# A change to a kernel

A Trainium2 kernel in Tile for eight cores. Each change is traced through the code before it is run; then its result is given, and at the end why.

## The inputs

From the reference program:

~~~python
D_MODEL = 1024
BATCH = 1
SEQ = 512
DEPTH = 2
CTX_LEN = 256
GRID_W = 64
N_MIXERS = 2
N_LAYERS_A = (DEPTH + 1) // 2
N_LAYERS_B = DEPTH // 2
BRANCH_WIDTH = D_MODEL
DA_HEAD_DIM = 64
DA_HEADS = BRANCH_WIDTH // (2 * DA_HEAD_DIM)
DA_QK_WIDTH = DA_HEADS * 2 * DA_HEAD_DIM
DA_IN_WIDTH = 2 * DA_QK_WIDTH + 2 * BRANCH_WIDTH
GQ_HEAD_DIM = 128
GQ_HEADS = BRANCH_WIDTH // GQ_HEAD_DIM
GQ_KV_HEADS = 2
GQ_Q_WIDTH = GQ_HEADS * GQ_HEAD_DIM
GQ_KV_WIDTH = GQ_KV_HEADS * GQ_HEAD_DIM
GQ_IN_WIDTH = GQ_Q_WIDTH + 2 * GQ_KV_WIDTH + BRANCH_WIDTH
ROPE_THETA = 10000.0
Q_BLOCK = 128
NORM_EPS = 1e-6
kernel_name = "hybrid_diffattn_gqa_prefix_backbone"
_drawn_inputs = setup_float32
def setup_float32(seed: int = 0) -> dict:
    key = jax.random.key(0)
    ks = jax.random.split(key, 16)
    f32 = jnp.float32
    D = D_MODEL
    s_in = D ** -0.5
    return {
        "x": jax.random.normal(ks[0], (BATCH, SEQ, D), f32),
        "c": jax.random.normal(ks[1], (BATCH, D), f32),
        "ctx": jax.random.normal(ks[2], (BATCH, CTX_LEN, D), f32),
        "c_ctx": jax.random.normal(ks[3], (D,), f32),
        "ada_w": jax.random.normal(ks[4], (DEPTH, D, 3 * D), f32) * (0.5 * s_in),
        "ada_b": jax.random.normal(ks[5], (DEPTH, 3 * D), f32) * 0.01,
        "pre_g": 1.0 + 0.05 * jax.random.normal(ks[6], (DEPTH, D), f32),
        "post_g": 1.0 + 0.05 * jax.random.normal(ks[7], (DEPTH, D), f32),
        "w_out": jax.random.normal(ks[8], (DEPTH, BRANCH_WIDTH, D), f32) * (BRANCH_WIDTH ** -0.5),
        "a_w_in": jax.random.normal(ks[9], (N_LAYERS_A, D, DA_IN_WIDTH), f32) * s_in,
        "a_lambda": jax.random.normal(ks[10], (N_LAYERS_A, 4, DA_HEAD_DIM), f32) * 0.1,
        "a_subln_g": 1.0 + 0.05 * jax.random.normal(ks[11], (N_LAYERS_A, 2 * DA_HEAD_DIM), f32),
        "b_w_in": jax.random.normal(ks[12], (N_LAYERS_B, D, GQ_IN_WIDTH), f32) * s_in,
        "b_qk_g": 1.0 + 0.05 * jax.random.normal(ks[13], (N_LAYERS_B, 2, GQ_HEAD_DIM), f32),
    }
def setup_float32(seed=0):
    import zlib
    import numpy as np
    out = dict(_drawn_inputs(seed))
    spreads = {}
    factors = {'post_g': 2.771, 'a_subln_g': 3.446, 'b_qk_g': 8.0}
    for name, (base, spread) in spreads.items():
        noise = np.random.default_rng([zlib.crc32(name.encode()), seed]).standard_normal(out[name].shape)
        drawn = base * np.exp(spread * noise) if base else spread * noise
        out[name] = __import__('jax').numpy.asarray(drawn.astype(out[name].dtype))
    for name, factor in factors.items():
        out[name] = (out[name] * factor).astype(out[name].dtype)
    return out
def setup_inputs():
    return {k: jnp.asarray(v).astype(jnp.bfloat16) for k, v in setup_float32(0).items()}
~~~

## The kernel

This version passes the check below.

~~~python
import contextlib
import math
import numpy as np
import concourse.bass as bass
from concourse import mybir
BF = mybir.dt.bfloat16
FP = mybir.dt.float16
F32 = mybir.dt.float32
AF = mybir.ActivationFunctionType
OP = mybir.AluOpType
AX = mybir.AxisListType
EPS = 1e-6
CORES = ("core_a", "core_b", "hbm")
def input_shard_spec():
    return {"ada_w": (None, None, CORES), "x": (None, CORES, None), "ctx": (None, CORES, None)}
def _rot(width):
    half = width // 2
    m = np.zeros((128, 128), np.float32)
    for base in range(0, 128, width):
        for d in range(half):
            m[base + d, base + half + d] = -1.0
            m[base + half + d, base + d] = 1.0
    return m.T
def _tables(head_dim):
    tok = np.arange(512)
    rows, cols = tok // 64, tok % 64
    ad = head_dim // 2
    fr = 10000.0 ** (-np.arange(0, ad, 2, dtype=np.float32) / ad)
    ang = np.concatenate([rows[:, None] * fr, cols[:, None] * fr], -1)
    reps = 128 // ang.shape[1]
    return np.tile(np.cos(ang), (1, reps)).T, np.tile(np.sin(ang), (1, reps)).T
def kernel(tc, ins, outs):
    nc = tc.nc
    out = outs[0]
    V, A, G, PE, SY = nc.vector, nc.scalar, nc.gpsimd, nc.tensor, nc.sync
    groups = [list(range(8))]
    ident_np = np.eye(128, dtype=np.float16)
    cosA, sinA = _tables(64)
    byrow = (np.arange(128) % 32 < 16)[:, None]
    tabA_np = np.concatenate([_rot(64)] + [
        f for t in (cosA, sinA)
        for f in (np.where(byrow, t[:, ::64], 1.0), np.where(byrow, 1.0, t[:, :64]))], 1).astype(np.float16)
    cosB, sinB = _tables(128)
    tabB = np.zeros((8, 128, 192), np.float32)
    for r in range(8):
        tabB[r, :, 0:64] = cosB[:, 64 * r : 64 * r + 64]
        tabB[r, :, 64:96] = 1.0
        tabB[r, :, 96:160] = sinB[:, 64 * r : 64 * r + 64]
    pair_np = (np.arange(128)[:, None] % 64 == np.arange(128)[None, :] % 64).astype(np.float32)
    ident_d = nc.inline_tensor(ident_np, name="ident_d")
    tabA_d = nc.inline_tensor(tabA_np, name="taba_d")
    rotB_d = nc.inline_tensor(_rot(128).astype(np.float16), name="rotb_d")
    tabB_d = nc.inline_tensor(tabB.reshape(1024, 192).astype(np.float16), name="tabb_d")
    pair_d = nc.inline_tensor(pair_np, name="pair_d")
    with tc.sbuf_pool(name="sb", bufs=1) as sb, tc.psum_pool(name="ps", bufs=1) as psp:
        def T(shape, dt, name, **kw):
            return sb.tile(shape, dt, name=name, **kw)
        def PP(shape, dt=F32, name="pp"):
            return psp.tile(shape, dt, name=name, tag="pp", bufs=2)
        def PS(shape, dt=F32, name="pS"):
            return psp.tile(shape, dt, name=name, tag="pS", bufs=2)
        def PO(shape, dt=F32, name="po"):
            return psp.tile(shape, dt, name=name, tag="po", bufs=1)
        def PM(shape, dt=F32, name="pm"):
            return psp.tile(shape, dt, name=name, tag="pm", bufs=1)
        modall0 = T([128, 24, 2], F32, "modall0")
        modall1 = T([128, 24, 2], F32, "modall1")
        oall = T([128, 8, 96], FP, "oall")
        kall = T([128, 8, 192], FP, "kall")
        vall = T([128, 6, 256], FP, "vall")
        hX = [T([128, 4, 512], FP, f"hX{c}", tag=f"hX{c}") for c in range(2)]
        hC = T([128, 8, 256], FP, "hC", tag="hC")
        fin = [T([128, 8, 256], BF, f"fin{h}") for h in range(2)]
        c16 = T([16, 128], BF, "c16")
        ident = T([128, 128], FP, "ident")
        with tc.collective(
            replica_groups=groups,
            shared_outs=[modall0[:], modall1[:], oall[:], kall[:], vall[:], fin[0][:], fin[1][:], hX[0][:], hX[1][:], hC[:]],
            sems=10,
        ) as cc, contextlib.ExitStack() as es:
            es.enter_context(tc.manual_schedule())
            def bc(ap, shape):
                return ap.to_broadcast(shape)
            def exch(k, dst, src, acquire, **pat):
                n = cc.remote_dma_broadcast_einops(dst, src, remote_sem=cc.sems[k], **pat)
                cc.wait_inc(cc.sems[k], n, acquire=[acquire])
            aw = [T([128, 8, 384], BF, f"aw{l}") for l in range(2)]
            vrows = T([83, 128], BF, "vrows")
            lam_in = T([128, 2, 2, 64], BF, "lam_in")
            win = ins["a_w_in"].rearrange("o (k p) c -> p (o k) c", p=128)
            wb = ins["b_w_in"].rearrange("o (k p) c -> p (o k) c", p=128)
            wa = [T([128, 8, 128], BF, f"wa{s}", tag=f"wa{s}") for s in range(4)]
            tabA = T([128, 272], FP, "tabA")
            tabF = T([128, 2, 512], FP, "tabF", tag="t2c")
            xo = T([96, 1024], BF, "xo")
            wo = [T([128, 8, 1024], BF, "wo0"), None]
            wkv = T([128, 8, 512], BF, "wkv")
            rotB = T([128, 128], FP, "rotB")
            tabBs = T([128, 2, 96], FP, "tabBs")
            pairm = T([128, 128], F32, "pairm")
            wq = T([128, 8, 1024], BF, "wq")
            wz = T([128, 8, 1024], BF, "wz")
            identb = T([128, 128], BF, "identb")
            onesw = T([128, 512], BF, "onesw")
            ones = onesw[:, 0:128]
            onesh = T([128, 64], FP, "onesh")
            epsc = T([128, 1], F32, "epsc")
            lnc = T([128, 1], F32, "lnc")
            b40 = T([128, 1], F32, "b40")
            SY.dma_start(out=xo[0:64, :], in_=ins["x"][0])
            A.dma_start(out=c16[8:16, :], in_=ins["c_ctx"].rearrange("(k p) -> k p", p=128))
            SY.dma_start(out=c16[0:8, :], in_=ins["c"].rearrange("o (k p) -> (o k) p", p=128))
            V.memset(ident[:], 0.0)
            aw_src = ins["ada_w"][0].rearrange("(k p) m -> p k m", p=128)
            A.dma_start(out=aw[0][:, 0:4, :], in_=aw_src[:, 0:4, :])
            SY.dma_start(out=aw[0][:, 4:8, :], in_=aw_src[:, 4:8, :])
            A.preload_act_table_set("natural_log_exp_and_others")
            V.memset(onesw[:], 1.0)
            V.memset(epsc[:], EPS)
            V.memset(b40[:], 40.0)
            V.memset(lnc[:], -0.5 * math.log(128.0))
            G.affine_select(out=ident[:], in_=ident[:], compare_op=OP.not_equal, fill=1.0, base=0,
                            pattern=[[-1, 128]], channel_multiplier=1)
            pid = nc.sync.partition_id()
            G.dma_start(out=xo[64:96, :], in_=ins["ctx"][0])
            G.dma_start(out=vrows[0:48, :], in_=ins["ada_b"].rearrange("l (k p) -> (l k) p", p=128))
            G.dma_start(out=vrows[48:64, :], in_=ins["pre_g"].rearrange("l (k p) -> (l k) p", p=128))
            G.dma_start(out=vrows[64:80, :], in_=ins["post_g"].rearrange("l (k p) -> (l k) p", p=128))
            G.dma_start(out=vrows[80:82, :], in_=ins["b_qk_g"].rearrange("o l p -> (o l) p"))
            G.dma_start(out=vrows[82:83, :], in_=ins["a_subln_g"][:, :])
            def load_wa(s):
                SY.dma_start(out=wa[s][:], in_=win[:, :, bass.ds(pid * 128 + s * 1024, 128)])
            load_wa(1)
            SY.dma_start(out=tabA[:], in_=tabA_d[:])
            def warm(n, m):
                p = PO([128, 512], name="warm")
                for _ in range(n):
                    PE.matmul(p[:, 0 : m.shape[-1]], ones, m, start=True, stop=True)
            warm(9, onesw[:])
            sc = T([16, 128], FP, "sc")
            zc = T([16, 128], F32, "zcc")
            ssx = T([96, 1], F32, "ssx")
            rsx = T([96, 1], F32, "rsx")
            dgx = T([96, 96], FP, "dgx")
            junkv = T([96, 1024], BF, "junkv", tag="t2b")
            RX, RC_ = slice(0, 64), slice(64, 96)
            def rs_ln(r):
                A.activation(rsx[r, :], ssx[r, :], AF.Ln, scale=1.0 / 1024, bias=epsc[r, :])
            def rs_exp(r):
                A.activation(rsx[r, :], rsx[r, :], AF.Exp, scale=-0.5)
                V.tensor_scalar(dgx[r, r], ident[r, r], rsx[r, :], None, op0=OP.mult)
            V.scalar_tensor_tensor(junkv[RX, :], xo[RX, :], 1.0, xo[RX, :], op0=OP.mult, op1=OP.mult,
                                   accum_out=ssx[RX, :])
            V.tensor_scalar(zc[:], c16[:], -40.0, None, op0=OP.max)
            rs_ln(RX)
            A.activation(zc[:], zc[:], AF.Exp, scale=-1.0)
            rs_exp(RX)
            A.activation(zc[:], zc[:], AF.Ln, bias=1.0)
            A.activation(zc[:], zc[:], AF.Exp, scale=-1.0)
            ph = [PP([128, 4, 64], name="ph") for _ in range(2)]
            for k in range(8):
                PE.matmul(ph[k // 4][:, k % 4, :], xo[RX, k * 128 : k * 128 + 128], dgx[RX, RX], start=True, stop=True)
            hsx = [T([128, 4, 64], FP, f"hsx{c}") for c in range(2)]
            V.tensor_copy(hsx[0][:], ph[0][:])
            V.tensor_tensor(sc[:], zc[:], c16[:], op=OP.mult)
            pt = PM([128, 16], FP)
            warm(3, onesw[:])
            PE.transpose(pt[:], sc[:], ident[0:16, 0:16])
            scT = T([128, 2, 8], FP, "scT")
            V.tensor_copy(scT[:].rearrange("p a b -> p (a b)"), pt[:])
            V.tensor_copy(hsx[1][:], ph[1][:])
            warm(2, onesw[:])
            A.activation(junkv[RC_, :], xo[RC_, :], AF.Square, accum_out=ssx[RC_, :])
            hsc = T([128, 8, 32], FP, "hsc")
            def ada(l, p):
                for m in range(3):
                    for k in range(8):
                        PE.matmul(p[:, m, :], aw[l][:, k, m * 128 : m * 128 + 128], scT[:, :, k],
                                  start=(k == 0), stop=(k == 7))
            def ada_send(l, dst, p):
                loc = T([128, 3, 2], F32, f"modloc{l}")
                V.tensor_copy(loc[:], p[:])
                exch(l, dst[:].rearrange("p (r m) v -> p r (m v)", r=8), loc[:].rearrange("p m v -> p (m v)"),
                     dst[:], repeat="R p f -> S p R f")
                return loc
            def hx(sem, dst, src):
                exch(sem, dst, src, dst, repeat="R p k t -> S p k R t")
            hx(7, hX[0][:].rearrange("p k (r t) -> p k r t", r=8), hsx[0][:])
            pada0 = PM([128, 3, 2])
            ada(0, pada0)
            warm(3, onesw[:])
            rs_ln(RC_)
            rs_exp(RC_)
            loc0 = ada_send(0, modall0, pada0)
            V.tensor_copy(wa[0][0:1, 0, 0:1], loc0[0:1, 0, 0:1])
            load_wa(0)
            G.memset(onesh[:], 1.0)
            for i, f in enumerate((tabA[:, 128:200], tabA[:, 200:272])):
                G.tensor_tensor(tabF[:, i, :].rearrange("p (r c) -> p r c", r=8), bc(f[:, 0:8].unsqueeze(2), [128, 8, 64]),
                                bc(f[:, 8:72].unsqueeze(1), [128, 8, 64]), op=OP.mult)
                if i == 0:
                    hx(8, hX[1][:].rearrange("p k (r t) -> p k r t", r=8), hsx[1][:])
            V.tensor_copy(identb[:], ident[:])
            pv = PM([128, 83], BF)
            PE.transpose(pv[:], vrows[:], identb[0:83, 0:83])
            vT = T([128, 83], F32, "vT")
            V.tensor_copy(vT[:], pv[:])
            phc = PS([128, 8, 32], name="phc")
            for k in range(8):
                PE.matmul(phc[:, k, :], xo[64:96, k * 128 : k * 128 + 128], dgx[64:96, 64:96], start=True, stop=True)
            A.activation(hsc[:], phc[:], AF.Copy)
            hx(9, hC[:].rearrange("p k (r t) -> p k r t", r=8), hsc[:])
            for w_ in (2, 3):
                G.tensor_copy(wa[w_][0:1, 0, 0:1], hsc[0:1, 0, 0:1])
            load_wa(2)
            load_wa(3)
            G.dma_start(out=lam_in[:].rearrange("p a b c -> p (a b c)"),
                        in_=ins["a_lambda"].rearrange("o a b -> (o a b)").partition_broadcast(128))
            warm(2, onesw[:])
            SY.dma_start(out=aw[1][:], in_=ins["ada_w"][1].rearrange("(k p) m -> p k m", p=128))
            SY.dma_start(out=rotB[:], in_=rotB_d[:])
            SY.dma_start(out=tabBs[:].rearrange("p a b -> p (a b)"), in_=tabB_d[bass.ds(pid * 128, 128), :])
            SY.dma_start(out=pairm[:], in_=pair_d[:])
            SY.dma_start(out=wo[0][:], in_=ins["w_out"][0].rearrange("(k p) d -> p k d", p=128))
            SY.dma_start(out=wkv[:], in_=wb[:, :, 1024:1536])
            SY.dma_start(out=wq[:], in_=wb[:, :, 0:1024])
            def mods(l, src):
                m = T([128, 24, 2], F32, f"mod{l}")
                V.tensor_tensor(m[:], src[:], bc(vT[:, 24 * l : 24 * l + 24].unsqueeze(2), [128, 24, 2]), op=OP.add)
                s = T([128, 8, 2], F32, f"scl{l}")
                V.scalar_tensor_tensor(s[:], m[:, 8:16, :], 1.0,
                                       bc(vT[:, 48 + 8 * l : 56 + 8 * l].unsqueeze(2), [128, 8, 2]),
                                       op0=OP.add, op1=OP.mult)
                g = T([128, 8, 2], F32, f"gp{l}")
                G.tensor_tensor(g[:], m[:, 16:24, :], bc(vT[:, 64 + 8 * l : 72 + 8 * l].unsqueeze(2), [128, 8, 2]),
                                op=OP.mult)
                return m, s, g
            def spread(src, name):
                t = T([128, 8, 96], FP, name)
                G.tensor_copy(t[:, :, 0:64], bc(src[:, :, 0:1], [128, 8, 64]))
                G.tensor_copy(t[:, :, 64:96], bc(src[:, :, 1:2], [128, 8, 32]))
                return t
            mod0, scl0, gp0 = mods(0, modall0)
            G0 = spread(gp0, "G0")
            hT = T([128, 8, 768], FP, "hT", tag="big16")
            rotA, cA, sA = tabA[:, 0:128], tabF[:, 0, :], tabF[:, 1, :]
            def modul(k, v):
                src = hX[k // 4][:, k % 4, :] if v == 0 else hC[:, k, :]
                dst = hT[:, k, 0:512] if v == 0 else hT[:, k, 512:768]
                if k % 3 == 2:
                    A.activation(dst, src, AF.Identity, scale=scl0[:, k, v : v + 1], bias=mod0[:, k, v : v + 1])
                else:
                    V.tensor_scalar(dst, src, scl0[:, k, v : v + 1], mod0[:, k, v : v + 1], op0=OP.mult, op1=OP.add)
            def pj(s, lo, hi, p, ks):
                for k in ks:
                    PE.matmul(p[:], wa[s][:, k, :], hT[:, k, lo:hi], start=(k == 0), stop=(k == 7))
            pkx = PP([128, 512], name="pkx")
            pqx = PP([128, 512], name="pqx")
            for k in range(4):
                modul(k, 0)
                pj(1, 0, 512, pkx, (k,))
            for k in range(4, 8):
                modul(k, 0)
                pj(1, 0, 512, pkx, (k,))
            pxo = PS([128, 8, 96], BF, name="pxo")
            for k in range(8):
                PE.transpose(pxo[:, k, :], xo[:, k * 128 : k * 128 + 128], identb[0:96, 0:96])
            xoT = T([128, 8, 96], FP, "xoT")
            A.activation(xoT[:], pxo[:], AF.Copy)
            sqx = T([128, 8, 96], BF, "sqx")
            G.tensor_tensor(sqx[:], xoT[:], xoT[:], op=OP.mult)
            pj(0, 0, 512, pqx, range(8))
            kT = T([128, 768], FP, "kT")
            qT = T([128, 768], FP, "qT")
            def rope_a(dst, p, scl, nm):
                e = T([128, 512], FP, f"qe{nm}")
                A.activation(e[:], p[:], AF.Copy, scale=scl)
                a = T([128, 512], FP, f"qa{nm}")
                V.tensor_tensor(a[:], e[:], cA, op=OP.mult)
                return e, a
            def rope_b(dst, ea, nm):
                e, a = ea
                r = PM([128, 512])
                PE.matmul(r[:], rotA, e[:], start=True, stop=True)
                b = T([128, 512], FP, f"qb{nm}")
                V.tensor_tensor(b[:], r[:], sA, op=OP.mult)
                V.tensor_tensor(dst[:, 0:512], a[:], b[:], op=OP.add)
            for k in range(8):
                modul(k, 1)
            ka_ = rope_a(kT, pkx, 1.0, "k")
            pc = PO([128, 256], name="pkc")
            pj(1, 512, 768, pc, range(8))
            rope_b(kT, ka_, "k")
            qa_ = rope_a(qT, pqx, 0.125, "q")
            A.activation(kT[:, 512:768], pc[:], AF.Copy)
            pc = PS([128, 256], name="pqc")
            pj(0, 512, 768, pc, range(8))
            A.activation(qT[:, 512:768], pc[:], AF.Copy, scale=0.125)
            lpr = T([128, 2, 64], F32, "lpr")
            G.tensor_tensor(lpr[:], lam_in[:, :, 0, :], lam_in[:, :, 1, :], op=OP.mult)
            lsm = T([128, 2], F32, "lsm")
            nlam = T([128, 1], F32, "nlam")
            lam_init = 0.8 - 0.6 * math.exp(0.0)
            gsub = T([128, 1], F32, "gsub")
            def lam():
                V.tensor_reduce(lsm[:], lpr[:], axis=AX.X, op=OP.add)
                A.activation(lsm[:], lsm[:], AF.Exp)
                V.scalar_tensor_tensor(nlam[:], lsm[:, 1:2], -lam_init, lsm[:, 0:1], op0=OP.add, op1=OP.subtract)
                V.tensor_scalar(gsub[:], vT[:, 82:83], 1.0 - lam_init, None, op0=OP.mult)
            gz = T([128, 768], FP, "gz")
            vt = T([128, 6, 128], FP, "vt")
            osend = T([128, 8, 96], FP, "osend")
            prob, sps = {}, {}
            def vproj(t0, nt, p, i0=0):
                for t in range(nt):
                    for k in range(8):
                        PE.matmul(p[:, i0 + t, :], hT[:, k, (t0 + t) * 128 : (t0 + t + 1) * 128], wa[2][:, k, :],
                                  start=(k == 0), stop=(k == 7))
            zv = T([128, 768], FP, "zv")
            zs = [T([128, 512], F32, "zsx", tag="t2a"), T([128, 256], F32, "zsc", tag="t2b")]
            zg = T([128, 768], FP, "zg")
            def zev(p, lo, hi):
                V.tensor_scalar(zv[:, lo:hi], p, -40.0, None, op0=OP.max)
            def zact(lo, hi, part):
                t = zs[0][:, lo:hi] if lo < 512 else zs[1][:]
                if part == 0:
                    A.activation(t, zv[:, lo:hi], AF.Exp, scale=-1.0)
                elif part == 1:
                    A.activation(t, t, AF.Ln, bias=1.0)
                else:
                    A.activation(zg[:, lo:hi], t, AF.Exp, scale=-1.0)
                    G.tensor_tensor(gz[:, lo:hi], zv[:, lo:hi], zg[:, lo:hi], op=OP.mult)
            kc, kx = [4, 5], [0, 1, 2, 3, 4, 5]
            KS = {0: kx, 1: kx, 2: kx, 3: kx, 4: kc, 5: kc}
            mxs = {}
            def S(qt, s):
                nk = len(KS[qt])
                lo = KS[qt][0] * 128
                p = PS([128, nk * 128])
                for c0 in range(0, nk * 128, 512):
                    c1 = min(c0 + 512, nk * 128)
                    PE.matmul(p[:, c0:c1], qT[s * 64 : s * 64 + 64, qt * 128 : qt * 128 + 128],
                              kT[s * 64 : s * 64 + 64, lo + c0 : lo + c1], start=True, stop=True)
                sps[qt, s] = p
            def MX(qt, s):
                mx = T([128, 1], F32, "mx", bufs=8)
                V.tensor_reduce(mx[:], sps[qt, s][:], axis=AX.X, op=OP.max, negate=True)
                mxs[qt, s] = mx
            def EX(qt, s):
                nk = len(KS[qt])
                if qt == 2:
                    e = T([128, 768], FP, f"probx{s}", tag=f"hX{s}")
                else:
                    e = T([128, nk * 128], FP, "prob", bufs=4) if nk == 6 else T([128, 256], FP, "probc", bufs=4)
                dn = T([128, 1], F32, "dn", bufs=8)
                A.activation(e[:, 0 : nk * 128], sps[qt, s][:], AF.Exp, bias=mxs[qt, s][:], accum_out=dn[:])
                prob[qt, s] = (e, dn)
            def RC(qt, s):
                e, dn = prob[qt, s]
                rc = T([128, 1], F32, "rc", bufs=8)
                V.reciprocal(rc[:], dn[:])
                dg = T([128, 128], FP, "dg", bufs=8)
                if s == 0:
                    G.tensor_scalar(dg[:], ident[:], rc[:], None, op0=OP.mult)
                else:
                    G.tensor_scalar(dg[:], ident[:], rc[:], nlam[:], op0=OP.mult, op1=OP.mult)
                prob[qt, s] = (e, dg)
            ats = {}
            def TT(qt, wide=False):
                nk = len(KS[qt])
                at = T([128, 768], FP, "at", bufs=2)
                pcs = []
                pw_ = PS([128, 768], name="patw") if wide else None
                for j0 in range(0, nk, 4):
                    j1 = min(j0 + 4, nk)
                    p = pw_[:, j0 * 128 : j1 * 128] if wide else PP([128, (j1 - j0) * 128], name="pat")[:]
                    for j in range(j0, j1):
                        for s in range(2):
                            e, dg = prob[qt, s]
                            PE.matmul(p[:, (j - j0) * 128 : (j - j0 + 1) * 128], e[:, j * 128 : j * 128 + 128], dg[:],
                                      start=(s == 0), stop=(s == 1))
                    pcs.append((p, j0, j1))
                ats[qt] = (at, pcs)
            def TE(qt, swap=False):
                at, pcs = ats[qt]
                for p, j0, j1 in pcs:
                    if (j0 == 0) != swap:
                        V.tensor_copy(at[:, j0 * 128 : j1 * 128], p)
                    else:
                        A.activation(at[:, j0 * 128 : j1 * 128], p, AF.Copy)
            def PV(qt, po):
                at, _ = ats[qt]
                ks = KS[qt]
                for j in range(len(ks)):
                    PE.matmul(po, vt[:, ks[j], :], at[:, j * 128 : j * 128 + 128], start=(j == 0),
                              stop=(j == len(ks) - 1))
            tl = {}
            def tail_a(qt, n, po):
                sq = T([128, n * 128], BF, "sq0", bufs=2)
                A.activation(sq[:], po[:, 0 : n * 128], AF.Square)
                og = T([128, n * 128], FP, "og", bufs=2)
                V.scalar_tensor_tensor(og[:], po[:, 0 : n * 128], gsub[:], gz[:, qt * 128 : (qt + n) * 128],
                                       op0=OP.mult, op1=OP.mult)
                tl[qt] = sq, og, n
            def tail_b(qt):
                pm = PM([128, tl[qt][2] * 128])
                PE.matmul(pm[:], ones, tl[qt][0][:], start=True, stop=True)
                tl[qt] += (pm,)
            def tail_c(qt, eng):
                _, og, n, pm = tl[qt]
                rs = T([128, n * 128], F32, "rs0", bufs=2)
                A.activation(rs[:], pm[:], AF.Ln, scale=1.0 / 128, bias=epsc[:])
                rh = T([128, n * 128], FP, "rh0", bufs=2)
                A.activation(rh[:], rs[:], AF.Exp, scale=-0.5)
                if qt < 4:
                    dst = osend[:, 2 * qt : 2 * (qt + n), 0:64]
                    m = 2 * n
                else:
                    dst = osend[:, :, 64:96]
                    m = 8
                eng.tensor_tensor(dst, og[:].rearrange("p (a b) -> p a b", a=m),
                                  rh[:].rearrange("p (a b) -> p a b", a=m), op=OP.mult)
            def filler(po, n):
                for _ in range(n):
                    PE.matmul(po[:, 256:512], ones, onesw[:, 0:256], start=True, stop=True)
            def unit(qt, s):
                MX(qt, s)
                EX(qt, s)
            def rope_q():
                e, a = qa_
                r = PM([128, 512])
                PE.matmul(r[:], rotA, e[:], start=True, stop=True)
                return r, a
            rq, qa2 = rope_q()
            zc_p = PP([128, 256], name="pzc")
            pj(3, 512, 768, zc_p, range(0, 4))
            S(4, 0)
            S(4, 1)
            unit(4, 0)
            pj(3, 512, 768, zc_p, range(4, 8))
            zx_p = PP([128, 512], name="pzx")
            pj(3, 0, 256, zx_p[:, 0:256], range(0, 3))
            S(5, 0)
            unit(4, 1)
            S(5, 1)
            qb2 = T([128, 512], FP, "qbq")
            V.tensor_tensor(qb2[:], rq[:], sA, op=OP.mult)
            V.tensor_tensor(qT[:, 0:512], qa2[:], qb2[:], op=OP.add)
            pj(3, 0, 256, zx_p[:, 0:256], range(3, 8))
            unit(5, 0)
            S(0, 0)
            unit(5, 1)
            zev(zc_p[:], 512, 768)
            zact(512, 768, 0)
            zev(zx_p[:, 0:256], 0, 256)
            lam()
            S(0, 1)
            pj(3, 256, 512, zx_p[:, 256:512], range(8))
            zact(0, 256, 0)
            zact(512, 768, 1)
            zact(0, 256, 1)
            unit(0, 0)
            zact(512, 768, 2)
            RC(4, 0)
            RC(4, 1)
            RC(5, 0)
            RC(5, 1)
            pvx = PP([128, 4, 128], name="pvx")
            vproj(0, 2, pvx, 0)
            unit(0, 1)
            zev(zx_p[:, 256:512], 256, 512)
            S(1, 0)
            RC(0, 0)
            vproj(2, 2, pvx, 2)
            unit(1, 0)
            A.activation(vt[:, 0:4, :], pvx[:], AF.Copy)
            S(1, 1)
            RC(0, 1)
            TT(4)
            S(2, 0)
            unit(1, 1)
            pvc = PM([128, 2, 128], name="pvc")
            vproj(4, 2, pvc)
            zact(0, 256, 2)
            unit(2, 0)
            RC(1, 0)
            TE(4)
            S(2, 1)
            TT(5)
            A.activation(vt[:, 4:6, :], pvc[:], AF.Copy)
            TE(5, True)
            RC(1, 1)
            S(3, 0)
            unit(2, 1)
            RC(2, 0)
            TT(0)
            zact(256, 512, 0)
            po45 = PO([128, 512], name="po")
            PV(4, po45[:, 0:128])
            PV(5, po45[:, 128:256])
            unit(3, 0)
            S(3, 1)
            RC(2, 1)
            TE(0)
            pada = PM([128, 3, 2])
            ada(1, pada)
            zact(256, 512, 1)
            unit(3, 1)
            TT(1)
            ada_send(1, modall1, pada)
            RC(3, 0)
            zact(256, 512, 2)
            TE(1)
            po01 = PS([128, 512], name="po01")
            PV(0, po01[:, 0:128])
            psx = PM([128, 96])
            for k in range(8):
                PE.matmul(psx[:], ones, sqx[:, k, :], start=(k == 0), stop=(k == 7))
            TT(2, True)
            RC(3, 1)
            sxx = T([128, 96], F32, "sxx")
            tail_a(4, 2, po45)
            PV(1, po01[:, 128:256])
            TE(2)
            V.tensor_copy(sxx[:], psx[:])
            TT(3)
            tail_b(4)
            tail_a(0, 2, po01)
            TE(3)
            tail_c(4, G)
            po2 = PO([128, 512], name="po")
            PV(2, po2[:, 0:128])
            PV(3, po2[:, 128:256])
            tail_b(0)
            tail_a(2, 2, po2)
            tail_c(0, G)
            tail_b(2)
            mod1, scl1, gp1 = mods(1, modall1)
            S1 = spread(scl1, "S1")
            B1 = spread(mod1[:, 0:8, :], "B1")
            xs1 = T([128, 8, 96], FP, "xs1")
            dgg = T([128, 8, 128], FP, "dgg")
            tail_c(2, V)
            V.tensor_tensor(xs1[:], xoT[:], S1[:], op=OP.mult)
            pk2 = PP([128, 2, 2, 96], name="pk2")
            pv2 = PP([96, 2, 256], name="pv2")
            k2 = T([128, 2, 2, 96], FP, "k2")
            v2 = T([96, 2, 256], F32, "v2", tag="hC")
            def kproj(p, src):
                for g in range(2):
                    for k in range(8):
                        PE.matmul(p[:, g, :], wkv[:, k, g * 128 : g * 128 + 128], src[:, k, :], start=(k == 0), stop=(k == 7))
            def vproj1(p, src):
                for k in range(8):
                    PE.matmul(p, src[:, k, :], wkv[:, k, 256:512], start=(k == 0), stop=(k == 7))
            kproj(pk2[:, 0], xs1)
            vproj1(pv2[:, 0, :], xs1)
            kproj(pk2[:, 1], B1)
            vproj1(pv2[:, 1, :], B1)
            exch(2, oall[:], osend[:], oall[:], rearrange="R p S t -> S p R t")
            G.tensor_copy(wz[0:1, 0, 0:1], osend[0:1, 7, 63:64])
            SY.dma_start(out=wz[:], in_=wb[:, :, 1536:2560])
            for dt in range(8):
                G.tensor_scalar(dgg[:, dt, :], ident[:], gp1[:, dt, 0:1], None, op0=OP.mult)
            A.activation(k2[:], pk2[:], AF.Copy)
            A.activation(v2[:], pv2[:], AF.Copy)
            def rstd(dst, ssum, n, tmp):
                A.activation(tmp, ssum, AF.Ln, scale=1.0 / n, bias=epsc[0 : ssum.shape[0], :])
                A.activation(dst, tmp, AF.Exp, scale=-0.5)
            tg = T([128, 8, 96], FP, "tg")
            st = T([128, 8, 3, 96], BF, "st", tag="aw0")
            tgs = T([128, 8, 96], FP, "tgs")
            h1 = T([128, 8, 96], FP, "h1")
            DS = (slice(0, 5), slice(5, 8))
            YS = (slice(0, 4), slice(4, 6), slice(6, 8))
            ys = []
            for i, d in enumerate(YS):
                y = (PS, PS, PO)[i]([128, d.stop - d.start, 96], name="py")
                for dt in range(d.start, d.stop):
                    for k in range(8):
                        PE.matmul(y[:, dt - d.start, :], wo[0][:, k, dt * 128 : dt * 128 + 128], oall[:, k, :],
                                  start=(k == 0), stop=(k == 7))
                ys.append(y)
            pmy = PM([128, 96], name="pmy")
            pmx = PP([128, 96], name="pmx")
            pmg = PP([128, 96], name="pmg")
            def accum(p, c, d):
                for k in range(d.start, d.stop):
                    PE.matmul(p[:], ones, st[:, k, c, :], start=(k == 0), stop=(k == 7))
            def y_sq(i):
                A.activation(st[:, YS[i], 0, :], ys[i][:], AF.Square)
            def y_gate(i):
                d = YS[i]
                V.tensor_tensor(tg[:, d, :], ys[i][:], G0[:, d, :], op=OP.mult)
                V.tensor_tensor(st[:, d, 2, :], tg[:, d, :], xoT[:, d, :], op=OP.mult)
            def g_sq(i):
                A.activation(st[:, YS[i], 1, :], tg[:, YS[i], :], AF.Square)
            y_sq(0)
            y_gate(0)
            y_sq(1)
            g_sq(0)
            y_gate(1)
            accum(pmy, 0, YS[0])
            accum(pmy, 0, YS[1])
            accum(pmx, 2, YS[0])
            accum(pmg, 1, YS[0])
            y_sq(2)
            accum(pmy, 0, YS[2])
            y_gate(2)
            g_sq(1)
            g_sq(2)
            accum(pmx, 2, YS[1])
            accum(pmg, 1, YS[1])
            pg = PS([128, 512], name="pg")
            for dt in range(8):
                h = dt // 4
                PE.matmul(pg[h * 64 : h * 64 + 64, (dt % 4) * 128 : (dt % 4 + 1) * 128], onesh[:], dgg[:, dt, :],
                          start=True, stop=True)
            accum(pmx, 2, YS[2])
            accum(pmg, 1, YS[2])
            rt = T([128, 96], F32, "rt")
            ry = T([128, 96], F32, "ry")
            ryh = T([128, 96], FP, "ryh")
            ry2 = T([128, 96], F32, "ry2")
            A.activation(rt[:], pmy[:], AF.Ln, scale=1.0 / 1024, bias=epsc[:])
            A.activation(ry[:], rt[:], AF.Exp, scale=-0.5)
            A.activation(ry2[:], rt[:], AF.Exp, scale=-1.0)
            A.activation(ryh[:], rt[:], AF.Exp, scale=-0.5)
            grow = T([128, 512], F32, "grow", tag="wa0")
            A.activation(grow[:], pg[:], AF.Copy)
            V.tensor_tensor(tgs[:, DS[0], :], tg[:, DS[0], :], S1[:, DS[0], :], op=OP.mult)
            G.tensor_tensor(tgs[:, DS[1], :], tg[:, DS[1], :], S1[:, DS[1], :], op=OP.mult)
            pk = PS([128, 2, 96], name="pk")
            pvv = PS([96, 256], name="pvv")
            kproj(pk, tgs)
            vproj1(pvv[:], tgs)
            ptok = PO([96, 2], name="ptok")
            PE.matmul(ptok[:, 0:1], ryh[0:1, :], onesw[0:1, 0:1], start=True, stop=True)
            u = T([128, 96], F32, "u")
            w = T([128, 96], F32, "w")
            V.scalar_tensor_tensor(w[:], pmx[:], 2.0, ry[:], op0=OP.mult, op1=OP.mult)
            V.tensor_tensor(u[:], pmg[:], ry2[:], op=OP.mult)
            V.tensor_tensor(w[:], w[:], sxx[:], op=OP.add)
            V.tensor_tensor(u[:], u[:], w[:], op=OP.add)
            V.tensor_scalar(u[:], u[:], 0.0, None, op0=OP.max)
            rx = T([128, 96], FP, "rx")
            rstd(rx[:], u[:], 1024, rt[:])
            PE.matmul(ptok[:, 1:2], rx[0:1, :], onesw[0:1, 0:1], start=True, stop=True)
            kf = T([128, 2, 96], FP, "kf")
            OW = slice(0, 64)
            def h1_mul(e, d, a, src):
                e.tensor_tensor(h1[:, d, OW], src[:, d, OW], bc(a[:, OW].unsqueeze(1), [128, d.stop - d.start, 64]), op=OP.mult)
            def h1_add(e, d, b):
                e.tensor_tensor(h1[:, d, OW], h1[:, d, OW], b[:, d, OW], op=OP.add)
            h1_mul(G, DS[1], ryh, tgs)
            h1_add(G, DS[1], xs1)
            V.tensor_tensor(kf[:], pk[:], bc(ry[:].unsqueeze(1), [128, 2, 96]), op=OP.mult)
            V.tensor_tensor(kf[:], kf[:], k2[:, 0], op=OP.add)
            h1_mul(V, DS[0], ryh, tgs)
            V.tensor_tensor(kf[:], kf[:], bc(rx[:].unsqueeze(1), [128, 2, 96]), op=OP.mult)
            V.tensor_tensor(kf[:], kf[:], k2[:, 1], op=OP.add)
            ksq = T([128, 2, 96], BF, "ksq")
            A.activation(ksq[:], kf[:], AF.Square)
            kg = T([128, 2, 96], FP, "kg")
            V.tensor_scalar(kg[:], kf[:], vT[:, 81:82], None, op0=OP.mult)
            h1_mul(G, DS[1], rx, h1)
            h1_add(G, DS[1], B1)
            h1_add(V, DS[0], xs1)
            h1_mul(V, DS[0], rx, h1)
            h1_add(V, DS[0], B1)
            pmk = PM([128, 2, 96])
            PE.matmul(pmk[:], ones, ksq[:], start=True, stop=True)
            pr = PP([128, 2, 96], name="prk")
            PE.matmul(pr[:], rotB[:], kg[:], start=True, stop=True)
            cB, sB = tabBs[:, 0, :], tabBs[:, 1, :]
            krt = T([128, 2, 96], F32, "krt")
            krs = T([128, 2, 96], FP, "krs")
            rstd(krs[:], pmk[:], 128, krt[:])
            ka = T([128, 2, 96], FP, "ka")
            V.tensor_tensor(ka[:], kg[:], bc(cB.unsqueeze(1), [128, 2, 96]), op=OP.mult)
            kb = T([128, 2, 96], FP, "kb")
            V.tensor_tensor(kb[:], pr[:], bc(sB.unsqueeze(1), [128, 2, 96]), op=OP.mult)
            V.tensor_tensor(ka[:], ka[:], kb[:], op=OP.add)
            ko = T([128, 2, 96], FP, "ko")
            V.tensor_tensor(ko[:], ka[:], krs[:], op=OP.mult)
            x1 = T([128, 8, 64], FP, "x1")
            G.tensor_tensor(x1[:], tg[:, :, 0:64], bc(ryh[:, 0:64].unsqueeze(1), [128, 8, 64]), op=OP.mult)
            exch(3, kall[:], ko[:].rearrange("p g t -> p (g t)"), kall[:], repeat="R p f -> S p R f")
            tok = T([96, 2], F32, "tok")
            V.tensor_copy(tok[:], ptok[:])
            vf = T([96, 256], F32, "vf", tag="wa1")
            vo = T([96, 256], FP, "vo")
            V.scalar_tensor_tensor(vf[:], pvv[:], tok[:, 0:1], v2[:, 0, :], op0=OP.mult, op1=OP.add)
            V.scalar_tensor_tensor(vo[:], vf[:], tok[:, 1:2], v2[:, 1, :], op0=OP.mult, op1=OP.add)
            exch(4, vall[:], vo[:], vall[:], repeat="R (j i) c -> S (R i) j c", sizes={"j": 6, "i": 16})
            wo[1] = T([128, 8, 1024], BF, "wo1", tag="big16")
            G.tensor_copy(wo[1][0:1, 0, 0:1], vo[0:1, 0:1])
            SY.dma_start(out=wo[1][:], in_=ins["w_out"][1].rearrange("(k p) d -> p k d", p=128))
            qsq = T([128, 512], BF, "qsq")
            qg = T([128, 8, 64], FP, "qg")
            q1 = T([128, 8, 64], FP, "q1")
            qrs = T([128, 4], F32, "qrs")
            qrt = T([128, 4], F32, "qrt")
            zr = T([128, 8, 64], F32, "zr", tag="wa2")
            zv1 = T([128, 8, 64], FP, "zv1")
            z1 = T([128, 8, 64], F32, "z1", tag="t2a")
            pq, pz = {}, {}
            def hproj(p, w_, a):
                for h in range(4):
                    for k in range(8):
                        PE.matmul(p[:, h, :], w_[:, k, (4 * a + h) * 128 : (4 * a + h + 1) * 128], h1[:, k, OW],
                                  start=(k == 0), stop=(k == 7))
                return p
            def qpost_a(a):
                sl = slice(4 * a, 4 * a + 4)
                A.activation(qg[:, sl, :], pq[a][:], AF.Identity, scale=vT[:, 80:81])
                A.activation(qsq[:, 256 * a : 256 * a + 256].rearrange("p (h t) -> p h t", h=4), pq[a][:], AF.Square)
            def qpost_b(a, pr):
                sl = slice(4 * a, 4 * a + 4)
                PE.matmul(pr[:], rotB[:], qg[:, sl, :], start=True, stop=True)
                G.tensor_tensor(q1[:, sl, :], qg[:, sl, :], bc(cB[:, 0:64].unsqueeze(1), [128, 4, 64]), op=OP.mult)
                qb = T([128, 4, 64], FP, f"qb1{a}")
                V.tensor_tensor(qb[:], pr[:], bc(sB[:, 0:64].unsqueeze(1), [128, 4, 64]), op=OP.mult)
                V.tensor_tensor(q1[:, sl, :], q1[:, sl, :], qb[:], op=OP.add)
            kv5 = kall[:].rearrange("p r (g j i) -> p g j r i", g=2, j=6)
            pt1 = T([128, 6, 512], FP, "pt1", tag="aw1")
            oz1 = T([128, 8, 64], FP, "oz1")
            gz1 = T([128, 8, 64], FP, "gz1")
            def S1_(qt):
                g = qt // 2
                p = PS([128, 2, 512], name="ps1")
                for hf in range(2):
                    PE.matmul(p[:, hf, 0:384], q1[:, 2 * qt : 2 * qt + 2, :],
                              kv5[:, g, 3 * hf : 3 * hf + 3, :, :], start=True, stop=True)
                sps[qt] = p[:, :, 0:384]
            def M1(qt):
                mx = T([128, 1], F32, "mx", bufs=8)
                V.tensor_reduce(mx[:], sps[qt], axis=AX.XY, op=OP.max, negate=True)
                V.tensor_scalar(mx[:], mx[:], qrs[:, qt : qt + 1], None, op0=OP.mult)
                mxs[qt] = mx
            def X1(qt):
                mx = mxs[qt]
                e = T([128, 768], FP, "prob", bufs=4)
                dn = T([128, 1], F32, "dn", bufs=8)
                A.activation(e[:].rearrange("p (a b) -> p a b", a=2), sps[qt], AF.Exp,
                             scale=qrs[:, qt : qt + 1], bias=mx[:], accum_out=dn[:])
                prob[qt] = (e, dn)
            def R1(qt):
                e, dn = prob[qt]
                rc = T([128, 1], F32, "rc", bufs=8)
                V.reciprocal(rc[:], dn[:])
                dg = T([128, 128], FP, "dg", bufs=8)
                V.tensor_scalar(dg[:], ident[:], rc[:], None, op0=OP.mult)
                prob[qt] = (e, dg)
            pws = {}
            def T1(qt, wide=False):
                e, dg = prob[qt]
                pcs = []
                pw_ = PS([128, 6, 128], name="patw1") if wide else None
                for j0 in range(0, 6, 4):
                    j1 = min(j0 + 4, 6)
                    pa = pw_[:, j0:j1, :] if wide else PP([128, j1 - j0, 128], name="pat1")[:]
                    for j in range(j0, j1):
                        PE.matmul(pa[:, j - j0, :], e[:, j * 128 : j * 128 + 128], dg[:], start=True, stop=True)
                    pcs.append(pa)
                ats[qt] = pcs
                pws[qt] = pw_
            def E1a(qt):
                A.activation(pt1[:, 0:4, qt * 128 : qt * 128 + 128], ats[qt][0], AF.Copy)
            def E1b(qt):
                V.tensor_copy(pt1[:, 4:6, qt * 128 : qt * 128 + 128], ats[qt][1])
            pos = {}
            def P1(qt, po):
                g = qt // 2
                for j in range(6):
                    PE.matmul(po[:, 0:128], vall[:, j, g * 128 : g * 128 + 128], pt1[:, j, qt * 128 : qt * 128 + 128],
                              start=(j == 0), stop=(j == 5))
                pos[qt] = po
            def O1v(qt):
                V.tensor_tensor(oz1[:, 2 * qt : 2 * qt + 2, :], pos[qt][:, 0:128].rearrange("p (a b) -> p a b", a=2),
                                gz1[:, 2 * qt : 2 * qt + 2, :], op=OP.mult)
            def z_act(a, part):
                sl = slice(4 * a, 4 * a + 4)
                if part == 0 and a == 0:
                    V.tensor_scalar(zv1[:, sl, :], pz[a][:], -40.0, None, op0=OP.max)
                elif part == 1 and a == 0:
                    A.activation(z1[:, sl, :], zv1[:, sl, :], AF.Exp, scale=-1.0)
                elif part == 0:
                    A.activation(zr[:, sl, :], pz[a][:], AF.Relu, bias=b40[:])
                    G.tensor_scalar(zv1[:, sl, :], zr[:, sl, :], -40.0, None, op0=OP.add)
                elif part == 1:
                    A.activation(z1[:, sl, :], zr[:, sl, :], AF.Exp, scale=-1.0, bias=b40[:])
                elif part == 2:
                    A.activation(z1[:, sl, :], z1[:, sl, :], AF.Ln, bias=1.0)
                else:
                    A.activation(gz1[:, sl, :], z1[:, sl, :], AF.Exp, scale=-1.0)
                    G.tensor_tensor(gz1[:, sl, :], zv1[:, sl, :], gz1[:, sl, :], op=OP.mult)
            pq[0] = hproj(PP([128, 4, 64], name="pq0"), wq, 0)
            qpost_a(0)
            pq[1] = hproj(PP([128, 4, 64], name="pq1"), wq, 1)
            qpost_a(1)
            qpost_b(0, PS([128, 4, 64], name="prq0"))
            pz[0] = hproj(PO([128, 4, 64], name="pz0"), wz, 0)
            G.tensor_tensor(q1[:, 4:8, :], qg[:, 4:8, :], bc(cB[:, 0:64].unsqueeze(1), [128, 4, 64]), op=OP.mult)
            prq1 = PM([128, 4, 64], name="prq1")
            PE.matmul(prq1[:], rotB[:], qg[:, 4:8, :], start=True, stop=True)
            pmq = PS([128, 4], name="pmq")
            for t in range(4):
                PE.matmul(pmq[:, t : t + 1], qsq[:, t * 128 : t * 128 + 128], onesw[:, 0:1], start=True, stop=True)
            A.activation(qrt[:], pmq[:], AF.Ln, scale=1.0 / 128, bias=epsc[:])
            A.activation(qrs[:], qrt[:], AF.Exp, scale=-0.5, bias=lnc[:])
            z_act(0, 0)
            z_act(0, 1)
            z_act(0, 2)
            z_act(0, 3)
            G.tensor_tensor(x1[:], x1[:], xoT[:, :, 0:64], op=OP.add)
            S1_(0)
            pz[1] = hproj(PP([128, 4, 64], name="pz1"), wz, 1)
            M1(0)
            X1(0)
            qb11 = T([128, 4, 64], FP, "qb11")
            V.tensor_tensor(qb11[:], prq1[:], bc(sB[:, 0:64].unsqueeze(1), [128, 4, 64]), op=OP.mult)
            z_act(1, 0)
            S1_(1)
            M1(1)
            X1(1)
            V.tensor_tensor(q1[:, 4:8, :], q1[:, 4:8, :], qb11[:], op=OP.add)
            po0 = PO([128, 512], name="po0")
            filler(po0, 4)
            S1_(2)
            R1(0)
            T1(0)
            z_act(1, 1)
            E1a(0)
            M1(2)
            X1(2)
            S1_(3)
            R1(1)
            M1(3)
            z_act(1, 2)
            X1(3)
            z_act(1, 3)
            filler(po0, 4)
            px = PM([128, 512], name="px")
            for dt in range(8):
                h = dt // 4
                PE.matmul(px[h * 64 : h * 64 + 64, (dt % 4) * 128 : (dt % 4 + 1) * 128], x1[:, dt, :], ident[:],
                          start=True, stop=True)
            E1b(0)
            T1(1)
            R1(2)
            P1(0, po0)
            E1a(1)
            E1b(1)
            T1(2, True)
            A.activation(pt1[:, :, 256:384], pws[2][:], AF.Copy)
            R1(3)
            O1v(0)
            po1 = PO([128, 512], name="po1")
            P1(1, po1)
            T1(3, True)
            V.tensor_copy(pt1[:, :, 384:512], pws[3][:])
            O1v(1)
            yp = PP([128, 512], name="yp")
            def O1(qt):
                for k in (2 * qt, 2 * qt + 1):
                    for h in range(2):
                        PE.matmul(yp[h * 64 : h * 64 + 64, :], oz1[:, k, :], wo[1][:, k, h * 512 : h * 512 + 512],
                                  start=(k == 0), stop=(k == 7))
            O1(0)
            P1(2, PP([128, 512], name="po2"))
            O1v(2)
            P1(3, PO([128, 512], name="po3"))
            O1v(3)
            O1(1)
            O1(2)
            O1(3)
            x1r = T([128, 512], FP, "x1r", tag="t2c")
            A.activation(x1r[:], px[:], AF.Copy)
            ss = T([128, 1], F32, "ss")
            junk2 = T([128, 512], BF, "junk2")
            A.activation(junk2[:], yp[:], AF.Square, accum_out=ss[:])
            ty = T([128, 512], FP, "ty", tag="t2b")
            V.tensor_tensor(ty[:], yp[:], grow[:], op=OP.mult)
            pm = PO([128, 1])
            PE.matmul(pm[:], pairm[:], ss[:], start=True, stop=True)
            r1 = T([128, 1], F32, "r1")
            r2 = T([128, 1], F32, "r2")
            rstd(r2[:], pm[:], 1024, r1[:])
            fo = []
            for h in range(2):
                f = T([128, 256], BF, f"fo{h}")
                V.scalar_tensor_tensor(f[:], ty[:, h * 256 : h * 256 + 256], r2[:], x1r[:, h * 256 : h * 256 + 256],
                                       op0=OP.mult, op1=OP.add)
                fo.append(f)
            ns = [cc.remote_dma_broadcast_einops(fin[h][:], fo[h][:], remote_sem=cc.sems[5 + h], repeat="R p f -> S p R f")
                  for h in range(2)]
            ov = out[0].rearrange("(r t) (a c f) -> c a t r f", t=64, a=2, c=2)
            for h in range(2):
                cc.wait_inc(cc.sems[5 + h], ns[h], acquire=[fin[h][:]])
                for a in range(2):
                    (SY, A)[a].dma_start(out=ov[h, a], in_=fin[h][a * 64 : a * 64 + 64])
~~~

## The check

Each version is built for the chip and then run in the instruction-level simulator with its race detector on. The run must end, and the outputs must be finite and agree with the reference within bounds. A version can fail by a data race, a semaphore race, a deadlock, NaN or inf, wrong values, a read of memory that it has not written, or a refusal by the build. The simulator fills memory that was never written with NaN and refuses most reads of bytes that still belong to an earlier tile. Tile gives a tile its slot at its first write; tiles of one tag take their slots in the order in which the code first writes them, while other ready work may be reordered; a deadlock over slots is found when the kernel is built.

## Change 1, to the kernel above

~~~diff
--- before.py
+++ after.py
@@ -513,35 +513,31 @@
             TE(1)
             po01 = PS([128, 512], name="po01")
             PV(0, po01[:, 0:128])
-            psx = PM([128, 96])
-            for k in range(8):
-                PE.matmul(psx[:], ones, sqx[:, k, :], start=(k == 0), stop=(k == 7))
             TT(2, True)
             RC(3, 1)
             sxx = T([128, 96], F32, "sxx")
             tail_a(4, 2, po45)
             PV(1, po01[:, 128:256])
             TE(2)
-            V.tensor_copy(sxx[:], psx[:])
             TT(3)
+            TE(3)
             tail_b(4)
             tail_a(0, 2, po01)
-            TE(3)
-            tail_c(4, G)
+            mod1, scl1, gp1 = mods(1, modall1)
+            S1 = spread(scl1, "S1")
+            B1 = spread(mod1[:, 0:8, :], "B1")
+            xs1 = T([128, 8, 96], FP, "xs1")
+            dgg = T([128, 8, 128], FP, "dgg")
+            tail_c(4, V)
             po2 = PO([128, 512], name="po")
             PV(2, po2[:, 0:128])
             PV(3, po2[:, 128:256])
             tail_b(0)
             tail_a(2, 2, po2)
-            tail_c(0, G)
+            V.tensor_tensor(xs1[:], xoT[:], S1[:], op=OP.mult)
+            tail_c(0, V)
             tail_b(2)
-            mod1, scl1, gp1 = mods(1, modall1)
-            S1 = spread(scl1, "S1")
-            B1 = spread(mod1[:, 0:8, :], "B1")
-            xs1 = T([128, 8, 96], FP, "xs1")
-            dgg = T([128, 8, 128], FP, "dgg")
             tail_c(2, V)
-            V.tensor_tensor(xs1[:], xoT[:], S1[:], op=OP.mult)
             pk2 = PP([128, 2, 2, 96], name="pk2")
             pv2 = PP([96, 2, 256], name="pv2")
             k2 = T([128, 2, 2, 96], FP, "k2")
@@ -554,6 +550,10 @@
                 for k in range(8):
                     PE.matmul(p, src[:, k, :], wkv[:, k, 256:512], start=(k == 0), stop=(k == 7))
             kproj(pk2[:, 0], xs1)
+            psx = PM([128, 96])
+            for k in range(8):
+                PE.matmul(psx[:], ones, sqx[:, k, :], start=(k == 0), stop=(k == 7))
+            V.tensor_copy(sxx[:], psx[:])
             vproj1(pv2[:, 0, :], xs1)
             kproj(pk2[:, 1], B1)
             vproj1(pv2[:, 1, :], B1)
~~~

### Trace

1. The diff, in order.
 - Removed after `PV(0, ...)`: the `psx` tile (tag "pm", bufs=1) and its eight matmuls. Also removed is `V.tensor_copy(sxx[:], psx[:])` after `TE(2)`.
 - `TE(3)` moves ahead of `tail_b(4)`/`tail_a(0, 2, po01)`; this touches `at` and two "pp" tiles.
 - `mods(1, modall1)`, both `spread` calls, `xs1` and `dgg` move ahead of `tail_c(4)`; the code moved runs on V and G.
 - `tail_c(4)` and `tail_c(0)` change from G to V and write `osend`.
 - The `xs1` multiply moves ahead of `tail_c(0)`.
 - The `psx` matmuls and the `sxx` copy reappear after `kproj(pk2[:, 0], xs1)`.

2. Tag "pm", one slot. The first-write order was pada, psx, pm(4), pm(0), pm(2), pmy. Now it is pada, pm(4), pm(0), pm(2), psx, pmy. Can any writer wait on a reader queued behind it?
 - pm(4) needs the `loc` copy from pada, which `ada_send(1, ...)` issues earlier.
 - pm(0) needs the Ln of `tail_c(4)`, written before `tail_b(0)`.
 - pm(2) needs the Ln of `tail_c(0)`, before `tail_b(2)`.
 - psx needs the Ln of `tail_c(2)`, written before `pk2`.
 - pmy needs the `sxx` copy, which directly follows the psx matmuls.
 Each release precedes the next first write in the text, so no slot cycle forms.

3. `TE(3)` early. The `at` tiles (bufs=2) are first written in the order 4, 5, 0, 1, 2, 3, so `at(3)` reuses the slot of `at(1)`. Its last reader is `PV(1, po01[:, 128:256])`, still above `TE(2)`. The data of `TE(3)` comes from `TT(3)`, the line just above. The "pp" tiles of `TT(3)` take over from those of `TT(1)`, drained by `TE(1)`; `TT(2, True)` uses "pS". On ACT and V, `TE(3)` now precedes `tail_a(0)`, and none of its inputs comes from `tail_a(0)`.

4. Could `mods(1, modall1)` read `modall1` before arrival? The exchange and its `cc.wait_inc(cc.sems[k], n, acquire=[acquire])` stand in `ada_send(1, modall1, pada)`, before `RC(3, 0)`, and so still ahead. Could V blocking there stop a peer's send? A core's send needs `pada` from PE, the `loc` copy, which is earlier on V, and what stands ahead of it on G, all written before the new wait. Every core therefore sends before its V queue reaches the new wait, and there is no cross-core cycle.

5. V order after the change: `at(2)`, `at(3)`, `og(0)`, `m`, `s`, product of tail_c(4), `og(2)`, xs1, products of tail_c(0) and tail_c(2), sxx.
 - The tail_c(4) product needs `rh0` from ACT, which needs pm(4) from PE; `sq(4)` comes from ACT `tail_a(4)`. None needs later V work.
 - `og(2)` needs `PV(3)`, hence `at(3)`, already issued.
 - xs1 needs S1 from G; G needs `scl1` from V, earlier. G's `gp1` needs `m`, also earlier.
 - The sxx copy needs psx, which sits behind `kproj(pk2[:, 0], xs1)` on PE, and xs1 is earlier on V.
 No circle appears.

6. Two-slot tags `sq0`, `og`, `rs0`, `rh0`: uses are qt 4, 0, 2, with 256 columns each. The third use takes the slot of qt 4. `tail_a(2)` overwrites `sq(4)`, read by `tail_b(4)`, and `og(4)`, read by the tail_c(4) product; both are earlier in the text. `tail_c(2)` overwrites `rs(4)` and `rh(4)`, already consumed. Readers on V instead of G only change which engine's completion must be tracked, and Tile derives that dependency from the accesses.

7. Is V legal for `tail_c`? `og`, `rh` and `osend` are fp16 in SBUF, all at partition 0. So the different-quadrant hazard the Trainium skill gives in its Vector engine page does not arise. For qt=4 the shapes are m=8: [128,8,32] against `osend[:, :, 64:96]`. For qt=0 they are m=4: [128,4,64] into `osend[:, 0:4, 0:64]`. They match. `osend` is complete across qt 0, 2, 4 before `exch(2, ...)`.

8. psx between projections. Does its `start` disturb a group in pk2 or pv2? The Trainium skill's PSUM page says a first matmul clears bits over its own bank × quadrants. psx lies in the "pm" bank, while pk2 and pv2 are "pp" tiles, and the `kproj` groups are closed by then. `sqx` has its own name and no successor tile. `sxx` is first read at `V.tensor_tensor(w[:], w[:], sxx[:], op=OP.add)`, far below the copy.

9. Names: `xs1`, `S1`, `B1`, `mod1`, `gp1` and `dgg` are all bound before their uses. `mods` reads `vT`, filled early. PSUM and SBUF sizes do not change.

10. Weighing: the riskiest access is the early read of `modall1` on V, closed by the wait inside `ada_send`. The single "pm" slot is closed by the Ln of `tail_c(2)` standing ahead of psx. No fault was found, so the forecast is that the version passes.

Verdict before the run: it passes the check (chance of passing: 95 in 100).

### Result

The version passed the check.

## Why change 1 passed

A near version deadlocked:

~~~text
concourse.bass_interp.DeadlockException: Deadlock detected!
Tile pm_782 (needed by I-783, InstMatmult from kernel.py::407) is waiting for a slot of tag 'pm' (without tag= or offset=, a tile's tag is its name) of pool 'ps' (bufs=1); all of that tag's slots are held by pm_725.
If the tiles on a line above must be live at the same time, raise bufs= for their tag or give some of them another tag.
Core 0, ins I-803, InstActivation from kernel.py::412 deadlocked waiting for instruction I-783, InstMatmult from kernel.py::407 to complete in instruction I-803
[cut]
~~~

From that version to this one:

~~~diff
--- before.py
+++ after.py
@@ -514,7 +514,4 @@
             po01 = PS([128, 512], name="po01")
             PV(0, po01[:, 0:128])
-            psx = PM([128, 96])
-            for k in range(8):
-                PE.matmul(psx[:], ones, sqx[:, k, :], start=(k == 0), stop=(k == 7))
             TT(2, True)
             RC(3, 1)
@@ -541,5 +538,4 @@
             tail_c(0, V)
             tail_b(2)
-            V.tensor_copy(sxx[:], psx[:])
             tail_c(2, V)
             pk2 = PP([128, 2, 2, 96], name="pk2")
@@ -555,4 +551,8 @@
                     PE.matmul(p, src[:, k, :], wkv[:, k, 256:512], start=(k == 0), stop=(k == 7))
             kproj(pk2[:, 0], xs1)
+            psx = PM([128, 96])
+            for k in range(8):
+                PE.matmul(psx[:], ones, sqx[:, k, :], start=(k == 0), stop=(k == 7))
+            V.tensor_copy(sxx[:], psx[:])
             vproj1(pv2[:, 0, :], xs1)
             kproj(pk2[:, 1], B1)
~~~

The tightest place is the tag "pm", which has one slot. A tile's first write there waits until the previous tile's last reader is done.

In this version `psx` is written after `kproj(pk2[:, 0], xs1)`. By then pm(2) only needs the Ln of `tail_c(2, V)`, issued earlier, and `V.tensor_copy(sxx[:], psx[:])` follows directly and frees the slot before `pmy`. The tiles pm(4), pm(0) and pm(2) are each freed by the Ln of a `tail_c` that stands before the tag's next first write: the next `tail_b`, or for pm(2) the `psx` matmuls.

The near version wrote `psx` before `TT(2, True)` but copied it out only after `tail_b(2)`. Its pm(4) then waits for `psx` to be freed. The `sxx` copy sits on V behind the product of `tail_c(4, V)`, which needs the Ln of pm(4): a cycle. The message fits: `pm_782`, needed by a matmul, waits while `pm_725` holds the slot, and an activation waits for that matmul. Its lines and ids identify the parties. Line 407 is the matmul of `tail_b` and line 412 the Ln of `tail_c`. With tiles and instructions numbered by one counter, the 56 that the code makes from the first `psx` matmul to `TE(3)` fill 726 to 781. So `pm_725` is `psx`, `pm_782` is pm(4), and the same count reaches 803 at the Ln of `tail_c(4, V)`.

The rule comes from the code, `bufs=1` for `PM`, and from the message. In the starting kernel the `sxx` copy stood before `tail_b(4)`, which protected it.

The trace in hindsight. The forecast was right. Step 2 decided it: it listed each "pm" tile in first-write order with the reader that frees it, and the near version's message confirms that this tag was the dangerous one. Step 5 added the V and PE order that rules out a circle through `xs1`.

The recounts agree: three uses of the two-slot tags, 256 columns each, shapes [128,8,32] and [128,4,64], and `at(3)` following `at(1)`. Step 4's wait is met at the read of `modall1` in `mods`, since `cc.wait_inc` holds no engine itself; its conclusion stands. The pass settles the doubts about slots, and those about the moved `modall1` read in the simulator only; a chip run is not run.

To carry over. When a read-out of a tile in a one-slot PSUM tag is moved, check that it is issued before the tag's next first write, or else that nothing ahead of it on its engine needs that later tile or anything queued behind that first write.
